# A change to a kernel

A Trainium2 kernel in raw Bass. Each change is traced through the code before it is run; then its result is given, and at the end why.

## The inputs

From the reference program:

~~~python
D_MODEL = 1024
BATCH = 1
SEQ = 256
DEPTH = 2
CONV_CH = 512
CONV_K = 3
GLA_HEADS = 4
GLA_DK = 64
GLA_DV = 128
GLA_KW = GLA_HEADS * GLA_DK
GLA_VW = GLA_HEADS * GLA_DV
GLA_RANK = 16
GLA_TAU = 16.0
GLA_CHUNK = 64
N_BRANCH = 2
IN_SIZES = (CONV_CH, CONV_CH, CONV_CH, GLA_KW, GLA_KW, GLA_VW, GLA_VW, GLA_RANK, D_MODEL, D_MODEL)
IN_COLS = 3 * CONV_CH + 2 * GLA_KW + 2 * GLA_VW + GLA_RANK + 2 * D_MODEL
D_FF = 2816
N_EXPERTS = 8
TOP_K = 2
D_FF_EXPERT = 3584
N_DENSE = (DEPTH + 1) // 2
N_MOE = DEPTH // 2
EPS = 1e-6
kernel_name = "hybrid_conv_gla_moe_block"
_drawn_inputs = setup_inputs
def setup_inputs(seed: int = 0) -> dict:
    key = jax.random.key(seed)
    ks = jax.random.split(key, 24)
    f32 = jnp.float32
    def nrm(k, shape, fan_in):
        return jax.random.normal(k, shape, f32) * (fan_in ** -0.5)
    def gain(k, shape):
        return 1.0 + 0.02 * jax.random.normal(k, shape, f32)
    return {
        "x": jax.random.normal(ks[0], (BATCH, SEQ, D_MODEL), f32),
        "ln1_g": gain(ks[1], (DEPTH, D_MODEL)),
        "w_in": nrm(ks[2], (DEPTH, D_MODEL, IN_COLS), D_MODEL),
        "w_a2": nrm(ks[3], (DEPTH, GLA_RANK, GLA_KW), GLA_RANK),
        "b_a": 0.1 * jax.random.normal(ks[4], (DEPTH, GLA_KW), f32),
        "conv_w": nrm(ks[5], (DEPTH, CONV_K, CONV_CH), CONV_K),
        "gla_norm_g": gain(ks[6], (DEPTH, GLA_DV)),
        "w_branch": nrm(ks[7], (DEPTH, N_BRANCH, CONV_CH, D_MODEL), CONV_CH),
        "w_out": nrm(ks[8], (DEPTH, D_MODEL, D_MODEL), D_MODEL),
        "ln2_g": gain(ks[9], (DEPTH, D_MODEL)),
        "ffn_w_gate": nrm(ks[10], (N_DENSE, D_MODEL, D_FF), D_MODEL),
        "ffn_w_up": nrm(ks[11], (N_DENSE, D_MODEL, D_FF), D_MODEL),
        "ffn_w_down": nrm(ks[12], (N_DENSE, D_FF, D_MODEL), D_FF),
        "w_router": nrm(ks[13], (N_MOE, D_MODEL, N_EXPERTS), D_MODEL),
        "moe_w_gate": nrm(ks[14], (N_MOE, N_EXPERTS, D_MODEL, D_FF_EXPERT), D_MODEL),
        "moe_w_up": nrm(ks[15], (N_MOE, N_EXPERTS, D_MODEL, D_FF_EXPERT), D_MODEL),
        "moe_w_down": nrm(ks[16], (N_MOE, N_EXPERTS, D_FF_EXPERT, D_MODEL), D_FF_EXPERT),
        "final_g": gain(ks[17], (D_MODEL,)),
    }
def setup_inputs(seed=0):
    import zlib
    import numpy as np
    out = dict(_drawn_inputs(seed))
    spreads = {}
    factors = {}
    for name, (base, spread) in spreads.items():
        noise = np.random.default_rng([zlib.crc32(name.encode()), seed]).standard_normal(out[name].shape)
        drawn = base * np.exp(spread * noise) if base else spread * noise
        out[name] = __import__('jax').numpy.asarray(drawn.astype(out[name].dtype))
    for name, factor in factors.items():
        out[name] = (out[name] * factor).astype(out[name].dtype)
    return out
~~~

## The kernel

This version passes the check below. Parts that the changes do not touch are left out, as marked.

~~~python
from contextlib import ExitStack
import numpy as np
import concourse.bass as bass
from concourse import mybir
# ... lines 5 to 10 stand in the diff
P = 128
D = 1024
SEQ = 256
TB = SEQ // P
KT = D // P
# ... lines 16 to 21 left out
DV = 128
# ... lines 23 to 27 left out
L = 64
NCH = SEQ // L
FF = 2816
NE = 8
# ... lines 32 to 36 left out
CHUNK = 2048
PIECE = CHUNK // 2
R = 6
# ... lines 40 to 62 left out
WIDTH = [1024, 1024, 1024, 512]
OFF = [0, 1024, 2048, 3072]
ESTEPS = len(WIDTH)
LAST = ESTEPS - 1
PART = [w // P for w in WIDTH]
G_AT = [0, 16, 40, 64]
U_AT = [8, 24, 48]
D_AT = [32, 56, 72, 80]
HALF = CHUNK // 2
ITEM_HALVES = 84
RM = 21
W_HALVES = 9
MOE_AT = [R * CHUNK + HALF * p for p in range(W_HALVES)] + [CHUNK + HALF * p for p in range(10)] + [0, HALF]
def loaded(n):
    if G_AT[LAST] <= n < D_AT[LAST - 1]:
        return 2 * (n % 2 == 0)
    return 1
SLOTS = 96
GROUPS = SLOTS // 32
# ... lines 82 to 87 stand in the diff
assert sum(WIDTH) == FFE and ITEM_HALVES % RM == 0 and MOE_BASE // 2 % R == MOE_AT[W_HALVES] // CHUNK
K_ID, K_PW = 0, 128
K_BASE = K_PW + HEADS
K_TRI, K_ONE, K_IOTA, K_RESET = (K_BASE + P * n for n in range(4))
K_LVL = K_RESET + SEQ
# ... lines 93 to 100 stand in the diff
    c[:, K_ONE:K_ONE + P] = 1.0
    c[:, K_IOTA:K_IOTA + P] = a[None, :] + 1
    c[:, K_RESET:K_RESET + SEQ] = (np.arange(SEQ) % L != 0)[None, :]
    j, i = (a % L)[:, None], np.arange(L)[None, :]
    for n, m in enumerate(LEVELS):
        c[:, K_LVL + n * L:K_LVL + (n + 1) * L] = (j // (2 * m) == i // (2 * m)) & (i // m % 2 == 1) & (j // m % 2 == 0)
    c[:, K_LVL + NL * L:K_LVL + (NL + 1) * L] = j == i
# ... lines 108 to 113 stand in the diff
    with ExitStack() as ctx:
        def sb(name, shape, dt=F32):
            return ctx.enter_context(nc.sbuf_tensor(name, shape, dt))
        def sem(name):
            return ctx.enter_context(nc.semaphore(name))
        bank = [ctx.enter_context(nc.psum_tensor(f"bank{n}", [P, 512], F32)) for n in range(8)]
        WORK = 16904
        mem = sb("mem", [P, R * CHUNK + WORK])
        def raw(slot, first=0, size=CHUNK):
# ... lines 123 to 127 left out
        const = sb("const", [P, K_END])
        x = sb("x", [P, TB, D])
        gain = sb("gain", [P, D])
        xt_hi = sb("xt_hi", [P, KT, SEQ], F32R)
        xt_lo = sb("xt_lo", [P, KT, SEQ], F32R)
        area = sb("area", [P, 5632], F32R)
        ya_hi, ya_lo = (area[:, n * 1024:(n + 1) * 1024].rearrange("p (b t) -> p b t", b=CB) for n in (0, 1))
        yb_hi, yb_lo = (area[:, n * 1024:(n + 1) * 1024].rearrange("p (b t) -> p b t", b=CB) for n in (2, 3))
# ... lines 136 to 142 stand in the diff
        wr_raw = sb("wr_raw", [P, KT, NE])
        def carve(at, *shape):
            n = int(np.prod(shape))
            flat = mem[:, R * CHUNK + at:R * CHUNK + at + n]
            if len(shape) == 1:
                return flat
            names = "abcd"[:len(shape)]
            spec = f"p ({' '.join(names)}) -> p {' '.join(names)}"
            return flat.rearrange(spec, **dict(zip(names, shape)))
        qT, kT = carve(0, HP, SEQ), carve(512, HP, SEQ)
# ... lines 153 to 163 left out
        bb, zz, la = carve(11272, HP, SEQ), carve(11784, HP, SEQ), carve(12296, HP, SEQ)
        eb = la
        al = carve(10248, SEQ)
        KEPT = WORK - 4096
        assert KEPT >= max(R * CHUNK, 12808)
        hn = carve(KEPT, TB, D)
        gate = carve(KEPT, 2, KT, SEQ)
        sg = carve(KEPT + 2048, 512)
        hf = carve(KEPT + 2560, 2, 512)
        rt = carve(KEPT + 3584, 512)
# ... lines 174 to 179 stand in the diff
            return bank[n][:, :].rearrange("p (g h n) -> p g h n", g=2, h=2)[:, :, h, :]
        def moe_half(n, size=1):
            at = MOE_AT[n % RM]
            return mem[:, at:at + size * HALF]
# ... lines 184 to 188 left out
        rs = sb("rs", [P, TB])
        oss = sb("oss", [P, TB, HEADS])
        ors = sb("ors", [P, TB, HEADS])
        keys = sb("keys", [P, TB, MAX_ITEMS + 1])
        gates = sb("gates", [P, TB, MAX_ITEMS + 1])
        items = sb("items", [P, 1 + MAX_ITEMS], I32)
        ident = const[:, K_ID:K_ID + P]
        ones = const[:, K_ONE:K_ONE + P]
        params_in = sem("params_in")
        base_in, mix_in = sem("base_in"), sem("mix_in")
        x_in = [sem("x_in0"), sem("x_in1")]
        gain_in = sem("gain_in")
        raw_in = [sem(f"raw_in{n}") for n in range(R)]
        moe_in = [sem(f"moe_in{n}") for n in range(RM)]
        half_used = sem("half_used")
        hi_done, lo_done, piece_used = sem("hi_done"), sem("lo_done"), sem("piece_used")
        turned = sem("turned")
        y_full = sem("y_full")
        x_new = sem("x_new")
        sq_done, hn_done = sem("sq_done"), sem("hn_done")
        sq_half, ms_done, rs_done, oms_done, ors_done = (
            sem(n) for n in ("sq_half", "ms_done", "rs_done", "oms_done", "ors_done"))
        th_done, tl_done = sem("th_done"), sem("tl_done")
        dve_step, act_step, pool_step = sem("dve_step"), sem("act_step"), sem("pool_step")
        al_done, z_full, z_read, abs_done, log_done, b_done = (sem(n) for n in (
            "al_done", "z_full", "z_read", "abs_done", "log_done", "b_done"))
        q_done, k_done, v_done, xc_done, silu_done, gate_done, gs_done = (sem(n) for n in (
            "q_done", "k_done", "v_done", "xc_done", "silu_done", "gate_done", "gs_done"))
        eb_done, expo_done, exp_done, qk_done, kd_made, qi_done = (sem(n) for n in (
            "eb_done", "expo_done", "exp_done", "qk_done", "kd_made", "qi_done"))
        kdt_full, kdt_done, inc_full, st_done, sc_full, sc_done, o_full, o_sq, yb_done = (sem(n) for n in (
            "kdt_full", "kdt_done", "inc_full", "st_done", "sc_full", "sc_done", "o_full", "o_sq", "yb_done"))
        o_part = sem("o_part")
        gc_done, pa_done, pb_done = sem("gc_done"), sem("pa_done"), sem("pb_done")
        ya_made, ya_h, ya_l, yt_h, yt_l, mg_made, mg_h, mg_l = (sem(n) for n in (
            "ya_made", "ya_h", "ya_l", "yt_h", "yt_l", "mg_made", "mg_h", "mg_l"))
        sg_done, hf_done, fh_h, fh_l = (sem(n) for n in ("sg_done", "hf_done", "fh_h", "fh_l"))
        wr_h, wr_l, lg_full, dif_done, pex_done, mask_done, rank_full, routed, init_done = (
# ... lines 227 to 234 stand in the diff
        stored = sem("stored")
        def turns(ap, parts=2):
            return ap.rearrange("p (b a) -> p a b", b=parts)
# ... lines 238 to 245 left out
        def unit_read(l, name):
            kind, n = (name, 0) if name in ("alow", "q", "k") else (name[:2], int(name[2:] or 0) if name[:1] != "v" else 0)
# ... lines 248 to 259 left out
        def _(sp):
# ... lines 261 to 269 left out
            def load_gain(n, src):
                if n:
                    sp.wait_ge(hn_done, 4 * n)
                sp.dma_start(gain[:, :], src.partition_broadcast(P)).then_inc(gain_in, 16)
            for t in range(TB):
                sp.dma_start(x[:, t, :], x_d[0, t * P:(t + 1) * P, :]).then_inc(x_in[t], 16)
            sp.dma_start(const[:, 0:K_BASE], const_d[:, 0:K_BASE]).then_inc(base_in, 16)
# ... lines 277 to 282 left out
            sp.dma_start(const[:, K_BASE:K_END], const_d[:, K_BASE:K_END]).then_inc(params_in, 16)
            sp.dma_start(glag[:, :, :], gla_g_d.partition_broadcast(P)).then_inc(params_in, 16)
# ... lines 285 to 320 left out
            def load_item(e, free):
# ... lines 322 to 327 left out
                for s in range(LAST):
                    cols = slice(OFF[s], OFF[s] + WIDTH[s])
# ... lines 330 to 335 left out
                for k in range(0, KT, 2):
                    n = G_AT[LAST] + k
                    free(n + 1)
                    for h, w in enumerate((eg_d, eu_d)):
                        dst = moe_half(n, 2).rearrange("p (k h n) -> p k h n", k=2, h=2)[:, :, h, :]
                        sp.dma_start(dst, kn(w, k, 2, slice(OFF[LAST], FFE))).then_inc(moe_in[n % RM], 16)
# ... lines 342 to 344 left out
            def free_first(n):
                if n < W_HALVES:
                    sp.wait_ge(turned, N_TURNED + 6)
                elif n < RM:
                    sp.wait_ge(lo_done, 2 * (MOE_BASE // 2 - R + (n - W_HALVES) // 2) + 2)
                else:
                    sp.wait_ge(half_used, n - RM + 2)
            load_item(0, free_first)
            with sp.Fori(1, NE) as i:
                load_item(i, lambda n: sp.wait_ge(half_used, ITEM_HALVES * i + n - RM + 2))
            load_gain(4, fin_d)
            sp.wait_ge(routed, 1)
            n_items = sp.value_load(items[0:1, 0:1], min_val=NE, max_val=MAX_ITEMS)
            with sp.If(n_items > NE):
                with sp.Fori(NE, n_items) as i:
                    e = sp.value_load(items[0:1, bass.ds(i + 1, 1)], min_val=0, max_val=NE - 1)
                    load_item(e, lambda n: sp.wait_ge(half_used, ITEM_HALVES * i + n - RM + 2))
            for n in range(2 * TB):
                t, cols = n // 2, slice(512 * (n % 2), 512 * (n % 2) + 512)
                sp.wait_ge(hn_done, 4 * 4 + n + 1)
                sp.dma_start(out_d[0, t * P:(t + 1) * P, cols], hn[:, t, cols]).then_inc(stored, 16)
            sp.wait_ge(stored, 16 * 2 * TB)
        @block.scalar
        def _(act):
            cur = [0]
            chain = [0]
            def step(ins):
                chain[0] += 1
                ins.then_inc(act_step, 1)
                act.wait_ge(act_step, chain[0])
            def split(q, turn=None, used=None):
# ... lines 376 to 383 left out
                nc.scalar.copy(w_hi[:, q % H, :], src).then_inc(hi_done, 1)
# ... lines 385 to 392 left out
            def norm_squares(n, parts, done=0):
                for p in parts:
# ... lines 395 to 400 left out
                    cols = slice(512 * (p % 2), 512 * (p % 2) + 512)
                    nc.scalar.activation(hn[:, p // 2, cols], x[:, p // 2, cols], ACT.Square,
                                         accum_out=ss[:, p:p + 1]).then_inc(sq_done, 1)
# ... lines 404 to 408 left out
            for l in range(DEPTH):
# ... lines 410 to 425 left out
                nc.scalar.copy(halves(kT[:, :, :]), unturned(src[:, :], HP)).then_inc(k_done, 1)
# ... lines 427 to 429 left out
                for n in range(2):
                    after(3 + n)
                    src = full(l, f"v{n}")
                    nc.scalar.copy(halves(v[:, :, 256 * n:256 * n + 256]), unturned(src[:, :], TB)).then_inc(v_done, 1)
                act.wait_ge(b_done, l + 1)
                nc.scalar.activation(eb[:, :, :], bb[:, :, :], ACT.Exp, scale=1.0 / TAU).then_inc(eb_done, 1)
                for n in range(2):
                    after(5 + n)
                    src = full(l, f"xc{n}")
                    nc.scalar.copy(halves(cv[:, 2 * n:2 * n + 2, :]), unturned(src[:, :], 2)).then_inc(xc_done, 1)
# ... lines 440 to 445 left out
                nc.scalar.copy(ya_hi[:, :, :], cv[:, :, :]).then_inc(ya_h, 1)
# ... lines 447 to 472 left out
                for n in range(2):
                    after(23 + n)
                    for m in range(2):
                        act.wait_ge(mg_made, 4 * l + 2 * n + m + 1)
                        kk = 4 * n + 2 * m
                        nc.scalar.copy(xt_hi[:, kk:kk + 2, :], gate[:, 1, kk:kk + 2, :]).then_inc(mg_h, 1)
# ... lines 479 to 484 left out
                if l == 0:
                    act.wait_ge(params_in, 48)
                    nc.scalar.copy(wr_hi[:, :, :], wr_raw[:, :, :]).then_inc(wr_h, 1)
# ... lines 488 to 493 left out
                    nc.scalar.copy(fh_hi[:, 0, :, :], hf[:, 0, :].rearrange("p (k t) -> p k t", k=2)).then_inc(fh_h, 1)
                    with act.Fori(0, (STEPS - 1) // 2) as r:
                        for s in range(2):
                            first = q0 + 4 + 6 * s
# ... lines 498 to 502 left out
                            act.wait_ge(piece_used, 12 * r + first + 2)
# ... lines 504 to 512 left out
            nc.scalar.activation(rt[:, 64:66], rt[:, 66:68], ACT.Exp).then_inc(pex_done, 1)
            def output_split(used):
                act.wait_ge(half_used, used)
                nc.scalar.copy(ys_hi[:, 0:512], bank[4][:, :]).then_inc(ey_h, 1)
                nc.scalar.copy(ys_hi[:, 512:768], bank[5][:, 0:256]).then_inc(ey_h, 1)
            act.wait_ge(routed, 1)
            n_items = act.value_load(items[0:1, 0:1], min_val=NE, max_val=MAX_ITEMS)
            with act.Fori(0, n_items) as i:
                def gate_silu(s):
                    act.wait_ge(half_used, ITEM_HALVES * i + G_AT[s] + 8 + 1)
                    if s:
                        act.wait_ge(ehf_done, 2 * ESTEPS * i + 2 * s)
                    if s < LAST:
                        nc.scalar.activation(msg[:, 0:512], bank[0][:, :], ACT.Silu).then_inc(esg_done, 1)
                        nc.scalar.activation(msg[:, 512:768], bank[1][:, 0:256], ACT.Silu).then_inc(esg_done, 1)
                    else:
                        nc.scalar.activation(msg[:, 0:256].rearrange("p (g n) -> p g n", g=2), mixed(0, 0), ACT.Silu
                                             ).then_inc(esg_done, 1)
# ... lines 531 to 539 stand in the diff
            norm_squares(4, range(4), 4 * n_items)
        @block.vector
        def _(dve):
            cur = [0]
            chain = [0]
            def step(ins):
                chain[0] += 1
                ins.then_inc(dve_step, 1)
                dve.wait_ge(dve_step, chain[0])
# ... lines 549 to 561 left out
            def norm(n, add, between=None):
                def first_square(t):
                    dve.wait_ge(sq_done, 4 * n + 2 * t + 1)
                    nc.vector.tensor_scalar(ms[:, t:t + 1], ss[:, 2 * t:2 * t + 1], 1.0 / D, EPS, ALU.mult, ALU.add
                                            ).then_inc(sq_half, 1)
                def mean_square(t):
                    dve.wait_ge(sq_half, 2 * n + t + 1)
                    dve.wait_ge(sq_done, 4 * n + 2 * t + 2)
                    nc.vector.scalar_tensor_tensor(out=ms[:, t:t + 1], in0=ss[:, 2 * t + 1:2 * t + 2], scalar=1.0 / D,
                                                   in1=ms[:, t:t + 1], op0=ALU.mult, op1=ALU.add).then_inc(ms_done, 1)
                def scaled(p):
                    t, cols = p // 2, slice(512 * (p % 2), 512 * (p % 2) + 512)
                    if p % 2 == 0:
# ... lines 575 to 580 stand in the diff
                add(0)
                add(1)
                first_square(0)
# ... lines 584 to 600 left out
            def residual_add(p, src, n):
                t, cols = p // 2, slice(512 * (p % 2), 512 * (p % 2) + 512)
                own_x = x[:, t, cols].rearrange("p (b a) -> p b a", b=2)
                nc.vector.tensor_tensor(own_x, own_x, unturned(src[:, :])[:, 0, :, :], ALU.add).then_inc(x_new, 1)
            nc.vector.memset(zeros[:, :].bitcast(F32), 0.0).then_inc(init_done, 1)
# ... lines 606 to 608 left out
            for l in range(DEPTH):
# ... lines 610 to 629 left out
                nc.vector.tensor_copy(al[0:RANK, :].rearrange("p (b a) -> p b a", b=2),
                                      unturned(src[0:RANK, 0:SEQ])[:, 0, :, :]).then_inc(al_done, 1)
# ... lines 632 to 641 left out
                nc.vector.scalar_tensor_tensor(out=la[:, :, :], in0=zz[:, :, :], scalar=-1.0, in1=zz[:, :, :],
                                               op0=ALU.mult, op1=ALU.max).then_inc(abs_done, 1)
# ... lines 644 to 655 left out
                for n in range(2):
# ... lines 657 to 659 left out
                    nc.vector.tensor_tensor(halves(u[:, 2 * n:2 * n + 2, 2:SEQ + 2]), unturned(src[:, :], 2),
                                            halves(cv[:, 2 * n:2 * n + 2, :]), ALU.mult).then_inc(gc_done, 1)
# ... lines 662 to 671 left out
                def scores(batch):
                    h, first = batch // 2, 4 * (batch % 2)
# ... lines 674 to 692 left out
                for n in range(2):
# ... lines 694 to 696 left out
                    nc.vector.tensor_tensor(turned_cv, unturned(src[:, :], 2), turned_cv, ALU.mult).then_inc(ya_made, 1)
# ... lines 698 to 721 left out
                for t in range(TB):
# ... lines 723 to 728 left out
                    for h in range(HEADS):
                        cols = slice(h * DV, (h + 1) * DV)
# ... lines 731 to 734 left out
                def branch_a(n):
                    for m in range(2):
# ... lines 737 to 741 left out
                        nc.vector.tensor_tensor(half_gate, half_gate, unturned(src[:, :], 2), ALU.mult).then_inc(pa_done, 1)
# ... lines 743 to 751 left out
                for n in range(2):
                    for m in range(2):
# ... lines 754 to 757 left out
                        nc.vector.tensor_tensor(half_gate, half_gate, unturned(src[:, :], 2), ALU.mult).then_inc(pb_done, 1)
# ... lines 759 to 784 left out
                if l == 0:
                    until(base + MIX_PIECES + H)
                    def hidden(count, s, used):
                        dve.wait_ge(sg_done, count)
                        dve.wait_ge(piece_used, used)
                        nc.vector.tensor_tensor(hf[:, s, :], sg[:, :], bank[1][:, :], ALU.mult).then_inc(hf_done, 1)
                        dve.wait_ge(fh_h, count)
                        nc.vector.tensor_tensor(fh_lo[:, s, :, :], hf[:, s, :].rearrange("p (k t) -> p k t", k=2),
                                                fh_hi[:, s, :, :].bitcast(F32), ALU.subtract).then_inc(fh_l, 1)
# ... lines 794 to 826 left out
            def pick(logits, best, one):
# ... lines 828 to 833 left out
                for t in range(TB):
                    ins = nc.vector.tensor_scalar(one[:, t, :], rev, k1[:, t:t + 1], None, ALU.is_equal)
                step(ins)
            pick(lg, m1, one1)
            step(nc.vector.scalar_tensor_tensor(out=lg, in0=one1, scalar=-3.0e38, in1=lg, op0=ALU.mult, op1=ALU.add))
# ... lines 839 to 841 left out
            dve.wait_ge(rank_full, 1)
            step(nc.vector.tensor_copy(cnt, bank[5][:, TB * NE:TB * NE + NE]))
            nc.vector.scalar_tensor_tensor(out=keys[:, :, 0:NE],
# ... lines 845 to 858 stand in the diff
            step(nc.vector.tensor_tensor_scan(run, const[:, K_ONE:K_ONE + LV * NE], over, 0.0, ALU.mult, ALU.add))
            nc.vector.tensor_copy(fitems[:, 1:1 + NE], const[:, K_EID:K_EID + NE])
            nc.vector.tensor_scalar(fitems[:, 0:1], run[:, LV * NE - 1:LV * NE], float(NE), None, ALU.add)
            for n in range(EXTRA):
                ins = nc.vector.scalar_tensor_tensor(out=sel[:, n, :], in0=run, scalar=float(n + 1), in1=over,
                                                     op0=ALU.is_equal, op1=ALU.mult)
            step(ins)
            step(nc.vector.tensor_reduce(deep, sel[:, :, NE:LV * NE], AX.X, ALU.add))
            def picked(pairs):
# ... lines 868 to 871 left out
                step(ins)
                for n, (_, dst) in enumerate(pairs):
                    ins = nc.vector.tensor_reduce(dst, prod[:, n, :, :], AX.X, ALU.add)
                step(ins)
            picked([(keys[:, t, 0:NE], keys[:, t, NE:NE + EXTRA]) for t in range(TB)]
                   + [(const[:, K_EID:K_EID + NE], fitems[:, 1 + NE:1 + NE + EXTRA])])
            for t in range(TB):
                ins = nc.vector.scalar_tensor_tensor(out=keys[:, t, NE:NE + EXTRA], in0=deep, scalar=-float(SLOTS),
                                                     in1=keys[:, t, NE:NE + EXTRA], op0=ALU.mult, op1=ALU.add)
# ... lines 881 to 892 stand in the diff
                dve.wait_ge(ey_h, count + 2)
                nc.vector.tensor_tensor(ys_lo[:, 512:768], bank[5][:, 0:256], ys_hi[:, 512:768].bitcast(F32), ALU.subtract
                                        ).then_inc(ey_l, 1)
            def residual(n, count, i):
                t, half = n // 2, n % 2
                dve.wait_ge(scat_full, count + 1)
                for q in (2 * half, 2 * half + 1):
                    cols = slice(256 * q, 256 * q + 256)
# ... lines 901 to 907 stand in the diff
            step(nc.vector.tensor_tensor(p2, pex, p1, ALU.mult))
            for t in range(TB):
                ins = nc.vector.tensor_scalar(gates[:, t, 1:1 + NE], one1[:, t, :], p1[:, t:t + 1], None, ALU.mult)
            step(ins)
            for t in range(TB):
                ins = nc.vector.scalar_tensor_tensor(out=gates[:, t, 1:1 + NE], in0=one2[:, t, :], scalar=p2[:, t:t + 1],
# ... lines 914 to 919 stand in the diff
                def hidden(s):
                    used, silu = (U_AT[s] if s < LAST else G_AT[s]) + 8, 2 * ESTEPS * i + 2 * s
                    dve.wait_ge(half_used, ITEM_HALVES * i + used + 1)
                    two, one = WIDTH[s] // 2, WIDTH[s] // 4
                    dve.wait_ge(esg_done, silu + 1)
                    if s < LAST:
                        h = mhf
                        nc.vector.tensor_tensor(h[:, 0:two], msg[:, 0:two], bank[2][:, :], ALU.mult).then_inc(ehf_done, 1)
                    else:
                        h = msg
                        h2 = h[:, 0:two].rearrange("p (g n) -> p g n", g=2)
                        nc.vector.tensor_tensor(h2, h2, mixed(0, 1), ALU.mult).then_inc(ehf_done, 1)
                    dve.wait_ge(esg_done, silu + 2)
                    up = bank[3][:, 0:256] if s < LAST else mixed(1, 1)[:, 0, :]
                    nc.vector.tensor_tensor(h[:, two:two + one], msg[:, two:two + one], up, ALU.mult).then_inc(ehf_done, 1)
                    dve.wait_ge(ehf_done, silu + 1)
                    nc.vector.transpose(eh[s % 2][:, 0:two], h[:, 0:two])
                    dve.wait_ge(ehf_done, silu + 2)
                    nc.vector.transpose(eh[s % 2][:, two:two + one], h[:, two:two + one]).then_inc(eh_done, 1)
                    if s < LAST:
                        dve.wait_ge(eh_done, ESTEPS * i + s + 1)
                output_split(2 * i)
# ... lines 942 to 953 stand in the diff
        def _(pool):
            chain = [0]
            def step(ins):
                chain[0] += 1
                ins.then_inc(pool_step, 1)
                pool.wait_ge(pool_step, chain[0])
# ... lines 960 to 965 left out
            for l in range(DEPTH):
                root(2 * l)
                for h in range(HP):
# ... lines 969 to 986 left out
                    nc.gpsimd.tensor_tensor(kdT[:, h, :], kT[:, h, :], exd[:, NL, :], ALU.mult).then_inc(kd_made, 1)
                    if h == 0:
                        pool.wait_ge(eb_done, l + 1)
                        nc.gpsimd.tensor_tensor(qiT[:, :, :], qT[:, :, :], eb[:, :, :], ALU.mult).then_inc(qi_done, 1)
# ... lines 991 to 1001 left out
                for t in range(TB):
                    g4 = gs[:, t, :].rearrange("p (h n) -> p h n", h=HEADS)
                    ins = nc.gpsimd.tensor_tensor(g4, g4, glag[:, l, :].unsqueeze(1).to_broadcast([P, HEADS, DV]), ALU.mult)
                ins.then_inc(gs_done, 1)
                for t in range(TB):
                    pool.wait_ge(oms_done, TB * l + t + 1)
# ... lines 1008 to 1013 stand in the diff
            def mm(out, lhs, rhs, first=False, last=False):
                return nc.tensor.matmul(out, lhs, rhs, start=first, stop=last, skip_group_check=True)
            def mm3(out, sta, mov, first=False, last=False):
                mm(out, sta[0], mov[0], first)
                mm(out, sta[0], mov[1])
                return mm(out, sta[1], mov[0], False, last)
# ... lines 1020 to 1031 left out
            def norm_transposed(n):
                for t in range(TB):
                    for m in range(4):
                        if m % 2 == 0:
                            pe.wait_ge(hn_done, 4 * n + 2 * t + m // 2 + 1)
# ... lines 1037 to 1072 left out
            for l in range(DEPTH):
# ... lines 1074 to 1094 left out
                def scores(batch):
                    h, first = batch // 2, 4 * (batch % 2)
# ... lines 1097 to 1101 left out
                    for m in range(first, min(first + 4, NL + 1)):
                        for c in range(NCH):
                            for a in range(2):
                                rows = slice(a * DK, (a + 1) * DK)
                                cols = slice(c * L, (c + 1) * L)
# ... lines 1107 to 1150 left out
                for t in range(TB):
                    for head in range(HEADS):
                        for c in range(2):
                            rows = slice(c * L, (c + 1) * L)
                            cols = slice(head * DV, (head + 1) * DV)
# ... lines 1156 to 1171 left out
                def branch(q0, y, first, names, l=l):
                    outs = [claim(l, name) for name in names]
                    for half in range(2):
                        w = pair(piece(q0 + half), lambda a: a.rearrange("p (k n) -> p k n", k=2))
                        for k in range(2):
                            kk = 2 * half + k
                            if first is not None and k == 0:
                                pe.wait_ge(yt_l, first + half + 1)
# ... lines 1180 to 1293 left out
            def strided(w, q):
                return w.rearrange("p (j q r) -> p j q r", q=4, r=32)[:, :, q, :]
            def gather():
                for g in range(GROUPS):
# ... lines 1298 to 1309 stand in the diff
                            at = (g * TB + t) * P
                            for q in range(4):
                                rows = slice(32 * q, 32 * q + 32)
                                ins = mm(bank[4 + q][:, 256 * t:256 * t + 256], perm_t[rows, at:at + P],
                                         ys[rows, 256 * g:256 * g + 256],
                                         t == 0 and ys is ys_hi and g == 0, ys is ys_lo and g == GROUPS - 1)
# ... lines 1316 to 1323 stand in the diff
                loads = [m for m in range(ITEM_HALVES) if m % RM == n % RM for _ in range(loaded(m))]
                if loaded(n):
                    count = sum(m <= n for m in loads)
                    pe.wait_ge(moe_in[n % RM], 16 * len(loads) * i + 16 * count)
                return moe_half(n)
            def wide_unit(i, banks, at, ks):
                for kk in ks:
                    w = half(i, at + kk)
                    for g in range(GROUPS):
                        cols = slice(g % 2 * 256, (g % 2 + 1) * 256)
                        for q in range(4):
                            ins = mm(banks[g // 2][32 * q:32 * q + 32, cols], ex[:, g, kk, :],
                                     strided(w, q), kk == 0 and g % 2 == 0, kk == KT - 1)
                    ins.then_inc(half_used, 1)
            def expert_down(i, s, blocks):
                for n in blocks:
                    w = half(i, D_AT[s] + n)
                    first, last = s == 0 and n == 0, s == LAST and n == PART[s] - 1
                    for g in range(GROUPS):
                        at = 32 * (g * PART[s] + n)
                        cols = slice(g % 2 * 256, (g % 2 + 1) * 256)
                        for q in range(4):
# ... lines 1346 to 1369 stand in the diff
                    pe.wait_ge(ehf_done, 2 * ESTEPS * i + 2 * s)
                    wide_unit(i, up_banks, U_AT[s], range(8))
                    pe.wait_ge(eh_done, ESTEPS * i + s)
                    expert_down(i, s - 1, range(8))
                pe.wait_ge(esg_done, 2 * ESTEPS * i + 2 * LAST)
# ... lines 1375 to 1397 stand in the diff
    from concourse.bass_utils import run_bass_kernel_spmd as _run
    nc = _bacc.Bacc("TRN2", target_bir_lowering=False, num_devices=1, dynamic_dma_scratch_size=1024)
# ... lines 1400 to 1409 stand in the diff
    args.append(nc.dram_tensor("out_0_dram", (1, SEQ, D), F32, kind="ExternalOutput").ap())
    trunk(nc, *args)
    r = _run(nc, [arrays], core_ids=[0])
    return r.results[0]["out_0_dram"]
~~~

## The check

Each version is built for the chip and then run in the instruction-level simulator with its race detector on. The run must end, and the outputs must be finite and agree with the reference within bounds. A version can fail by a data race, a semaphore race, a deadlock, NaN or inf, wrong values, a read of memory that it has not written, or a refusal by the build. The simulator fills memory that was never written with NaN and refuses most reads of bytes that still belong to an earlier tile.

## Change 1, to the kernel above

~~~diff
--- before.py
+++ after.py
@@ -5,6 +5,7 @@
 F32 = mybir.dt.float32
 F32R = mybir.dt.float32r
 I32 = mybir.dt.int32
+F16 = mybir.dt.float16
 ALU = mybir.AluOpType
 ACT = mybir.ActivationFunctionType
 AX = mybir.AxisListType
@@ -82,6 +83,8 @@
 LV = (SEQ - 1) // SLOTS
 EXTRA = (SEQ * TOPK) // (SLOTS + 1)
 MAX_ITEMS = NE + EXTRA
+QUARTERS = 4
+QW = D // QUARTERS
 MIX_BASE = [0, MIX_PIECES + FFN_PIECES]
 FFN_BASE = MIX_PIECES
 MOE_BASE = 2 * MIX_PIECES + FFN_PIECES
@@ -93,8 +96,11 @@
 K_REV = K_LVL + (NL + 1) * L
 K_EID = K_REV + NE
 K_END = K_EID + NE
+K_ROW = K_END
+K_SLOT = K_ROW + SEQ
+K_ALL = K_SLOT + GROUPS
 def constants():
-    c = np.zeros((P, K_END), np.float32)
+    c = np.zeros((P, K_ALL), np.float32)
     a = np.arange(P)
     c[:, K_ID:K_ID + P] = a[:, None] == a[None, :]
     c[:, K_TRI:K_TRI + P] = a[:, None] < a[None, :]
@@ -108,6 +114,8 @@
     c[:, K_REV:K_REV + NE] = NE - np.arange(NE)[None, :]
     c[:, K_EID:K_EID + NE] = np.arange(NE)[None, :]
     c[:, K_PW:K_PW + HEADS] = -0.5
+    c[:, K_ROW:K_ROW + SEQ] = QUARTERS * np.arange(SEQ)[None, :] + a[:, None] // 32
+    c[:, K_SLOT:K_SLOT + GROUPS] = 32 * np.arange(GROUPS)[None, :] + a[:, None] % 32 + 1
     return c
 def trunk(nc, x_d, ln1_d, w_in_d, w_a2_d, small_d, gla_g_d, w_br_d, w_out_d, ln2_d, fg_d, fu_d, fd_d,
           w_r_d, eg_d, eu_d, ed_d, fin_d, const_d, out_d):
@@ -136,7 +144,13 @@
         fh_hi, fh_lo = (area[:, n * 1024:(n + 1) * 1024].rearrange("p (s k t) -> p s k t", s=2, k=2) for n in (0, 1))
         ys_hi, ys_lo = area[:, 0:768], area[:, 768:1536]
         perm_t = area[:, 1536:2304]
-        perm = area[:, 2304:3072].rearrange("p (b g s) -> p b g s", b=TB, g=GROUPS)
+        perm = area[:, 2304:2304 + TB * SLOTS].rearrange("p (b s) -> p b s", b=TB)
+        KEYS = MAX_ITEMS + 1
+        LATE = W_HALVES * HALF + 3 * 768
+        KEY_AT = LATE + SEQ // 2
+        FETCH_AT = KEY_AT + KEYS * SEQ // 2
+        hn_rows = nc.dram_tensor("hn_rows", (SEQ * QUARTERS, QW), F32, kind="Internal").ap()
+        key_cols = nc.dram_tensor("key_cols", (KEYS, SEQ), F16, kind="Internal").ap()
         zeros = sb("zeros", [P, P], F32R)
         wr_hi = sb("wr_hi", [P, KT, NE], F32R)
         wr_lo = sb("wr_lo", [P, KT, NE], F32R)
@@ -174,6 +188,14 @@
         lt = hf[0:NE, 0, 0:SEQ]
         ex = carve(W_HALVES * HALF, GROUPS, KT, 32)
         eh = [carve(W_HALVES * HALF + 768 * n, 768) for n in (1, 2)]
+        key_line = carve(LATE, SEQ // 2)[0:KEYS, :].bitcast(F16)
+        key_rows = carve(KEY_AT, KEYS * SEQ // 2).bitcast(F16).rearrange("p (i t) -> p i t", i=KEYS)
+        fetched = carve(FETCH_AT, GROUPS * QW)
+        slot_const = carve(FETCH_AT + GROUPS * QW, SEQ + GROUPS)
+        row_of, slot_of = slot_const[:, 0:SEQ], slot_const[:, SEQ:SEQ + GROUPS]
+        assert FETCH_AT + GROUPS * QW + SEQ + GROUPS <= KEPT + 2048
+        row_sum, row_f = rt[:, 0:SEQ], rt[:, SEQ:SEQ + GROUPS]
+        row_i = rt[:, SEQ + GROUPS:SEQ + 2 * GROUPS].bitcast(I32)
         msg = carve(KEPT + 2048, 768)
         mhf = carve(KEPT + 2816, 768)
         def mixed(n, h):
@@ -227,8 +249,11 @@
             sem(n) for n in ("wr_h", "wr_l", "lg_full", "dif_done", "pex_done", "mask_done",
                              "rank_full", "routed", "init_done"))
         rank_read, lt_done = sem("rank_read"), sem("lt_done")
-        perm_done, gather_full, ex_done, pt_full, pt_done = (sem(n) for n in (
-            "perm_done", "gather_full", "ex_done", "pt_full", "pt_done"))
+        perm_done, gather_full, ex_done, pt_done = (sem(n) for n in (
+            "perm_done", "gather_full", "ex_done", "pt_done"))
+        keys_turned, keys_copied = sem("keys_turned"), sem("keys_copied")
+        hn_out, keys_out, keys_in, rows_sum, rows_done, fetch_in = (sem(n) for n in (
+            "hn_out", "keys_out", "keys_in", "rows_sum", "rows_done", "fetch_in"))
         esg_done, ehf_done, eh_done = (sem(n) for n in ("esg_done", "ehf_done", "eh_done"))
         ey_h, ey_l, scat_full, scat_done = (sem(n) for n in (
             "ey_h", "ey_l", "scat_full", "scat_done"))
@@ -531,9 +556,6 @@
                         nc.scalar.activation(msg[:, 256:384], mixed(1, 0)[:, 0, :], ACT.Silu).then_inc(esg_done, 1)
                 output_split(ITEM_HALVES * i + 1)
                 gate_silu(0)
-                act.wait_ge(pt_full, i + 1)
-                nc.scalar.copy(perm_t[:, 0:512], bank[6][:, :])
-                nc.scalar.copy(perm_t[:, 512:768], bank[7][:, 0:256]).then_inc(pt_done, 1)
                 for s in range(1, ESTEPS):
                     gate_silu(s)
             output_split(ITEM_HALVES * n_items + 1)
@@ -575,6 +597,16 @@
                         dve.wait_ge(rs_done, 2 * n + t + 1)
                     if p == 0:
                         dve.wait_ge(gain_in, 16 * (n + 1))
+                    if n == 3:
+                        for q in (2 * (p % 2), 2 * (p % 2) + 1):
+                            def quarter(ap, q=q):
+                                return ap.rearrange("p (j q r) -> p j q r", q=QUARTERS, r=32)[:, :, q, :]
+                            ins = nc.vector.scalar_tensor_tensor(
+                                out=hn[:, t, q * QW:(q + 1) * QW].rearrange("p (j r) -> p j r", r=32),
+                                in0=quarter(x[:, t, :]), scalar=rs[:, t:t + 1], in1=quarter(gain[:, :]),
+                                op0=ALU.mult, op1=ALU.mult)
+                        ins.then_inc(hn_done, 1)
+                        return
                     nc.vector.scalar_tensor_tensor(out=hn[:, t, cols], in0=x[:, t, cols], scalar=rs[:, t:t + 1],
                                                    in1=gain[:, cols], op0=ALU.mult, op1=ALU.mult
                                                    ).then_inc(hn_done, 1)
@@ -845,14 +877,10 @@
                                            in0=bank[5][:, 0:TB * NE].rearrange("p (b e) -> p b e", b=TB),
                                            scalar=1.0, in1=mask, op0=ALU.add, op1=ALU.mult).then_inc(rank_read, 1)
             dve.wait_ge(rank_read, 1)
-            def make_perm(i):
-                for t in range(TB):
-                    for g in range(GROUPS):
-                        iota = const[:, K_IOTA + 32 * g:K_IOTA + 32 * g + 32].unsqueeze(1).to_broadcast([P, 4, 32])
-                        ins = nc.vector.tensor_scalar(perm[:, t, g, :].rearrange("p (r s) -> p r s", r=4), iota,
-                                                      keys[:, t, i], None, ALU.is_equal)
-                ins.then_inc(perm_done, 1)
-            make_perm(slice(0, 1))
+            for t in range(TB):
+                ins = nc.vector.tensor_scalar(perm[:, t, :], const[:, K_IOTA:K_IOTA + SLOTS], keys[:, t, 0:1], None,
+                                              ALU.is_equal)
+            ins.then_inc(perm_done, 1)
             for v in range(LV):
                 ins = nc.vector.tensor_scalar(over[:, v * NE:(v + 1) * NE], cnt, float(SLOTS * (v + 1)), None, ALU.is_gt)
             step(ins)
@@ -881,12 +909,24 @@
             step(ins)
             step(nc.vector.tensor_scalar(keys[:, :, NE:NE + EXTRA], keys[:, :, NE:NE + EXTRA], -float(SLOTS), None, ALU.add))
             nc.vector.tensor_copy(items[:, :], fitems).then_inc(routed, 1)
-            def gather_turn(item):
-                flat = ex.rearrange("p g k s -> p (g k s)")
-                dve.wait_ge(gather_full, 2 * item + 1)
-                nc.vector.transpose(flat[:, 0:512], bank[0][:, :])
-                dve.wait_ge(gather_full, 2 * item + 2)
-                nc.vector.transpose(flat[:, 512:768], bank[1][:, 0:256]).then_inc(ex_done, 1)
+            ex_flat = ex.rearrange("p g k s -> p (g k s)")
+            def slot_rows(i):
+                def keys_of(j):
+                    return key_rows[:, bass.ds(j, 1), :].rearrange("p m t -> p (m t)")
+                dve.wait_ge(keys_in, 32)
+                for g in range(GROUPS):
+                    ins = nc.vector.tensor_scalar(perm_t[:, g * SEQ:(g + 1) * SEQ], keys_of(i), slot_of[:, g:g + 1], None,
+                                                  ALU.is_equal)
+                ins.then_inc(pt_done, 1)
+                for g in range(GROUPS):
+                    ins = nc.vector.scalar_tensor_tensor(out=row_sum, in0=keys_of(i + 1), scalar=slot_of[:, g:g + 1],
+                                                         in1=row_of, op0=ALU.is_equal, op1=ALU.mult,
+                                                         accum_out=row_f[:, g:g + 1])
+                    step(ins)
+                nc.vector.tensor_copy(row_i, row_f).then_inc(rows_done, 1)
+            def fetched_turn(i):
+                dve.wait_ge(fetch_in, 16 * GROUPS * i)
+                nc.vector.transpose(ex_flat, fetched).then_inc(ex_done, 1)
             def output_split(count):
                 dve.wait_ge(ey_h, count + 1)
                 nc.vector.tensor_tensor(ys_lo[:, 0:512], bank[4][:, :], ys_hi[:, 0:512].bitcast(F32), ALU.subtract)
@@ -901,7 +941,10 @@
                     ins = nc.vector.scalar_tensor_tensor(out=x[:, t, cols], in0=bank[4 + q][:, 256 * t:256 * t + 256], scalar=gates[:, t, i],
                                                          in1=x[:, t, cols], op0=ALU.mult, op1=ALU.add)
                 ins.then_inc(scat_done, 1)
-            gather_turn(0)
+            dve.wait_ge(gather_full, 1)
+            nc.vector.transpose(ex_flat[:, 0:512], bank[0][:, :])
+            dve.wait_ge(gather_full, 2)
+            nc.vector.transpose(ex_flat[:, 512:768], bank[1][:, 0:256]).then_inc(ex_done, 1)
             dve.wait_ge(pex_done, 1)
             step(nc.vector.tensor_scalar(p1, pex, 1.0, None, ALU.add))
             step(nc.vector.reciprocal(p1, p1))
@@ -914,6 +957,8 @@
                                                      in1=gates[:, t, 1:1 + NE], op0=ALU.mult, op1=ALU.add)
             step(ins)
             picked([(gates[:, t, 1:1 + NE], gates[:, t, 1 + NE:1 + NE + EXTRA]) for t in range(TB)])
+            dve.wait_ge(keys_turned, 1)
+            nc.vector.tensor_copy(key_line, bank[3][0:KEYS, SEQ:2 * SEQ]).then_inc(keys_copied, 1)
             dve.wait_ge(routed, 1)
             n_items = dve.value_load(items[0:1, 0:1], min_val=NE, max_val=MAX_ITEMS)
             with dve.Fori(0, n_items) as i:
@@ -942,12 +987,12 @@
                 for n in range(4):
                     residual(n, i, bass.ds(i, 1))
                 hidden(0)
-                dve.wait_ge(pt_full, i + 1)
-                make_perm(bass.ds(i + 1, 1))
-                for s in range(1, ESTEPS):
+                hidden(1)
+                slot_rows(i)
+                for s in range(2, ESTEPS):
                     hidden(s)
                 with dve.If(n_items > i + 1):
-                    gather_turn(i + 1)
+                    fetched_turn(i + 1)
             output_split(2 * n_items)
             norm(4, lambda p: residual(p, n_items, bass.ds(n_items, 1)))
         @block.gpsimd
@@ -1008,6 +1053,24 @@
                     nc.gpsimd.tensor_tensor(ors[:, t, :], oss[:, t, :], const[:, K_PW:K_PW + HEADS], ALU.pow
                                             ).then_inc(ors_done, 1)
                 root(2 * l + 1)
+            pool.wait_ge(hn_done, 4 * 4)
+            nc.gpsimd.dma_start(hn_rows.rearrange("(t p q) n -> p t (q n)", p=P, q=QUARTERS), hn[:, :, :]
+                                ).then_inc(hn_out, 16)
+            pool.wait_ge(routed, 1)
+            n_items = pool.value_load(items[0:1, 0:1], min_val=NE, max_val=MAX_ITEMS)
+            pool.wait_ge(hn_out, 16)
+            pool.wait_ge(keys_copied, 1)
+            nc.gpsimd.dma_start(key_cols[:, :], key_line).then_inc(keys_out, 16)
+            pool.wait_ge(keys_out, 16)
+            nc.gpsimd.dma_start(key_rows.rearrange("p i t -> p (i t)"),
+                                key_cols.rearrange("i t -> (i t)").partition_broadcast(P)).then_inc(keys_in, 16)
+            nc.gpsimd.dma_start(slot_const, const_d[:, K_ROW:K_ALL]).then_inc(keys_in, 16)
+            with pool.Fori(1, n_items) as i:
+                pool.wait_ge(rows_done, i)
+                for g in range(GROUPS):
+                    nc.gpsimd.indirect_dma_start(fetched[:, g * QW:(g + 1) * QW], None, hn_rows[:, :],
+                                                 bass.IndirectOffsetOnAxis(ap=row_i[:, g:g + 1], axis=0)
+                                                 ).then_inc(fetch_in, 16)
             root(2 * DEPTH)
         @block.tensor
         def _(pe):
@@ -1298,12 +1361,14 @@
                     cols = slice(g % 2 * 256, (g % 2 + 1) * 256)
                     for t in range(TB):
                         for q in range(4):
-                            ins = mm(bank[g // 2][32 * q:32 * q + 32, cols], perm[:, t, g, 0:32].bitcast(F32),
-                                     strided(hn[:, t, :], q), t == 0 and g % 2 == 0, t == TB - 1)
+                            ins = mm(bank[g // 2][32 * q:32 * q + 32, cols],
+                                     perm[:, t, 32 * g:32 * g + 32].bitcast(F32), hn[:, t, q * QW:(q + 1) * QW],
+                                     t == 0 and g % 2 == 0, t == TB - 1)
                     if g:
                         ins.then_inc(gather_full, 1)
             def scatter(ys_count):
                 pe.wait_ge(ey_l, ys_count)
+                pe.wait_ge(pt_done, ys_count - 1)
                 for t in range(TB):
                     for ys in (ys_hi, ys_lo):
                         for g in range(GROUPS):
@@ -1316,8 +1381,9 @@
                 ins.then_inc(scat_full, 1)
             pe.wait_ge(rank_full, 1)
             pe.wait_ge(rank_read, 1)
-            mm(bank[4][:, :], zeros[:, :], zeros[:, 0:1].to_broadcast([P, 512]), True, True)
-            mm(bank[5][:, :], zeros[:, :], zeros[:, 0:1].to_broadcast([P, 512]), True, True).then_inc(half_used, 1)
+            for n in range(4, 8):
+                ins = mm(bank[n][:, :], zeros[:, :], zeros[:, 0:1].to_broadcast([P, 512]), True, True)
+            ins.then_inc(half_used, 1)
             pe.wait_ge(perm_done, 1)
             gather()
             def half(i, n):
@@ -1346,24 +1412,22 @@
                             ins = mm(bank[4 + g // 2][32 * q:32 * q + 32, cols], eh[s % 2][:, at:at + 32],
                                      w[:, q * 256:(q + 1) * 256], first and g % 2 == 0, last)
                     ins.then_inc(half_used, 1)
-            def gather_next(i):
-                pe.wait_ge(perm_done, i + 2)
-                pe.wait_ge(ehf_done, 2 * ESTEPS * (i + 1))
-                gather()
             gate_banks, up_banks = (bank[0], bank[1]), (bank[2], bank[3])
-            def item(i, more, lead):
+            def item(i, lead, first=False):
                 pe.wait_ge(ex_done, i + 1)
+                if not first:
+                    pe.wait_ge(ehf_done, 2 * ESTEPS * i)
                 wide_unit(i, gate_banks, G_AT[0], range(8))
+                if first:
+                    pe.wait_ge(routed, 1)
+                    for t in range(TB):
+                        ins = nc.tensor.transpose(bank[3][0:KEYS, SEQ + t * P:SEQ + (t + 1) * P], keys[:, t, :], ident)
+                    ins.then_inc(keys_turned, 1)
                 wide_unit(i, up_banks, U_AT[0], range(4))
                 if lead:
                     scatter(i + 1)
                 wide_unit(i, up_banks, U_AT[0], range(4, 8))
                 pe.wait_ge(scat_done, 4 * i + 4)
-                for g in range(GROUPS):
-                    for t in range(TB):
-                        k = g * TB + t
-                        ins = nc.tensor.transpose(bank[6 + k // 4][:, k % 4 * P:(k % 4 + 1) * P], perm[:, t, g, :].bitcast(F32), ident)
-                ins.then_inc(pt_full, 1)
                 for s in range(1, LAST):
                     pe.wait_ge(esg_done, 2 * ESTEPS * i + 2 * s)
                     wide_unit(i, gate_banks, G_AT[s], range(8))
@@ -1375,23 +1439,16 @@
                 wide_unit(i, gate_banks, G_AT[LAST], range(8))
                 pe.wait_ge(eh_done, ESTEPS * i + LAST)
                 expert_down(i, LAST - 1, range(8))
-                if more:
-                    gather_next(i)
-                else:
-                    with pe.If(n_items > i + 1):
-                        gather_next(i)
                 pe.wait_ge(eh_done, ESTEPS * i + ESTEPS)
                 expert_down(i, LAST, range(4))
-                pe.wait_ge(pt_done, i + 1)
-            for i in range(NE - 1):
-                item(i, True, True)
+            for i in range(NE):
+                item(i, i > 0, i == 0)
             pe.wait_ge(routed, 1)
             n_items = pe.value_load(items[0:1, 0:1], min_val=NE, max_val=MAX_ITEMS)
-            item(NE - 1, False, True)
             scatter(NE + 1)
             with pe.If(n_items > NE):
                 with pe.Fori(NE, n_items) as i:
-                    item(i, False, False)
+                    item(i, False)
                     scatter(i + 2)
 def kernel(**inputs):
     import concourse.bacc as _bacc
@@ -1400,10 +1457,12 @@
     a = {name: np.ascontiguousarray(value) for name, value in inputs.items()}
     taps = a["conv_w"].transpose(0, 2, 1).reshape(DEPTH, CB, P, TAPS).transpose(0, 2, 1, 3).reshape(DEPTH, P, CB * TAPS)
     bias = a["b_a"].reshape(DEPTH, HP, P).transpose(0, 2, 1)
+    by_quarter = a["w_router"].reshape(a["w_router"].shape[0], KT, QUARTERS, 32, NE).transpose(0, 2, 1, 3, 4)
+    w_router = np.ascontiguousarray(by_quarter.reshape(a["w_router"].shape))
     feed = [("x", a["x"]), ("ln1", a["ln1_g"]), ("w_in", a["w_in"]), ("w_a2", a["w_a2"]),
             ("small", np.ascontiguousarray(np.concatenate([taps, bias], axis=2))), ("gla_g", a["gla_norm_g"]),
             ("w_br", a["w_branch"]), ("w_out", a["w_out"]), ("ln2", a["ln2_g"]), ("fg", a["ffn_w_gate"]),
-            ("fu", a["ffn_w_up"]), ("fd", a["ffn_w_down"]), ("w_r", a["w_router"]), ("eg", a["moe_w_gate"]),
+            ("fu", a["ffn_w_up"]), ("fd", a["ffn_w_down"]), ("w_r", w_router), ("eg", a["moe_w_gate"]),
             ("eu", a["moe_w_up"]), ("ed", a["moe_w_down"]), ("fin", a["final_g"]), ("const", constants())]
     arrays = {f"in_{name}_dram": value for name, value in feed}
     args = [nc.dram_tensor(name, value.shape, F32, kind="ExternalInput").ap() for name, value in arrays.items()]
~~~

### Trace

1. The diff, in order.
- F16, `QUARTERS=4`, `QW=256`, `K_ROW`, `K_SLOT` and `K_ALL` add two constant tables.
- `perm` shrinks to [P, 2, 96]. New views `key_line`, `key_rows`, `fetched`, `slot_const`, `row_sum`, `row_f` and `row_i`, and DRAM `hn_rows` and `key_cols`.
- `pt_full` goes. `keys_turned`, `keys_copied`, `hn_out`, `keys_out`, `keys_in`, `rows_sum`, `rows_done` and `fetch_in` come.
- ACT no longer copies banks 6 and 7 into `perm_t`.
- DVE: norm 3 writes `hn` by quarters; `make_perm` becomes a single build; `slot_rows`, `fetched_turn` and a `key_line` copy from bank 3 are added.
- Pool: DMAs through DRAM and an indirect fetch per item.
- PE: `gather` uses the quarter layout; banks 4 to 7 are zeroed; `gather_next` and the perm transposes go; keys are transposed into bank 3; `item` gets new arguments, and the calls become `item(i, i > 0, i == 0)`.
- Host: `w_router` rows are permuted.

2. Space in `mem`. EXTRA = 512 // 97 = 5, MAX_ITEMS = 13, KEYS = 14. LATE = 9216 + 2304 = 11520, KEY_AT = 11648, FETCH_AT = 11648 + 1792 = 13440. `fetched` ends at 14208 and `slot_const` at 14467. KEPT = 16904 - 4096 = 12808, so the assert compares 14467 with 14856 and holds. These views overlay `hn` (12808 to 14856). Is `hn` still read when they are filled? Pool waits `hn_out` 16 for its own read. It also waits `keys_copied`, which follows `keys_turned`, a PE instruction issued after `gather()`; the Trainium skill's TensorE page states that matmuls complete in program order. That overlay is ordered.

3. Quarter layout. `hn` column q*256 + 32j + r holds feature 128j + 32q + r. The router rows are reshaped (KT, 4, 32) and moved to (4, KT, 32), the same order. `strided(hn, q)` formerly chose exactly that set, so `gather` gives the same product. `scaled(0)` now reads from both halves of `x[:, 0, :]`; its `rs_done` wait descends from `sq_done` for both halves of that t, so both halves are final.

4. Fetch layout. `hn_rows` row = 4*token + q, `row_of` = 4*token + p//32, `slot_of` = 32g + p%32 + 1. Partition 32q + s, column block g receives quarter q of the token in slot 32g + s, as banks 0 and 1 did. An empty slot sums to row 0, finite, and its `perm_t` column is zero. Keys are small integers, exact in fp16. `perm_t` column g*256 + token equals `at=(g*TB+t)*P` plus the token's offset in its t block. The values agree.

5. `fetched` and `row_i` reuse. Pool waits `rows_done >= i`. For i=1 that is `slot_rows(0)`, and `fetched_turn(1)` waits `fetch_in` 48. The next `slot_rows(1)` comes after that wait, so `row_i` is free. With i=12, `keys_of(13)` is the last of 14 rows, in bounds.

6. `step` inside `slot_rows`. The body is traced once inside `dve.Fori(0, n_items)`. With chain value C beforehand, the waits are `dve_step >= C+1, C+2, C+3`. Trip 0 is ordered. At trip 1 the semaphore already stands at C+3, so all three waits pass at once, and `nc.vector.tensor_copy(row_i, row_f)` has no wait for the last `accum_out`. The VectorE page of the Trainium skill says the drain does not make a same-engine read-after-write safe. That is a data race, met only if trip 1 is reached.

7. The key transposes. PE writes `bank[3][0:KEYS, SEQ + t*P ...]`, increments `keys_turned`, and goes straight to `wide_unit(i, up_banks, U_AT[0], range(4))`. For g=2 this writes `bank[3]` columns 0 to 255 on every quadrant. DVE reads bank 3 partitions 0 to 13, columns 256 to 511, after `keys_turned`. Does PE wait for `keys_copied`? Only Pool waits it. The bytes are disjoint, but bank and quadrant 0 are shared and nothing orders them; the skill's PSUM page makes this a possible collision. In time, the bank 2 groups come first: g=0 and g=1 are 8 matmuls before bank 3 is written. A DVE already waiting would probably have finished its one 256-column copy. The bank hazard is possible, not inevitable by timing.

8. The item 0 handshake. Formerly `item(i, True, True)` had `lead` true at i=0, so `scatter(1)` ran in item 0. The call is now `item(0, False, True)`, and `if lead: scatter(i + 1)` is skipped. PE then reaches `pe.wait_ge(scat_done, 4 * i + 4)`, that is 4.

9. Who raises `scat_done`? DVE's `residual`, in loop trip 0. Its wait is `dve.wait_ge(scat_full, count + 1)` with count = i = 0, so it needs `scat_full >= 1`. The line `ins.then_inc(scat_full, 1)` is the last of `scatter`. Does the new zeroing of banks 4 to 7 stand in for it? Its increment is `.then_inc(half_used, 1)` only. `residual` keeps its wait, as the diff leaves that line alone.

10. Can DVE get as far as this wait? `output_split(0)` needs `ey_h` 1 and 2; ACT gives them after `half_used >= 1`, which the zero matmuls raise. `ex_done` reaches 1 from the initial transposes. `keys_turned` is raised before the up units. So DVE enters `residual(0, 0, ...)` and stops at `scat_full >= 1`, value 0. PE stops at `scat_done >= 4`, value 0. The first possible scatter is in item 1, behind that PE wait. This is a closed cycle.

11. Totals confirm it. Before: scatters for items 0 to 7 plus `scatter(NE + 1)` make 9, and with n_items=8 the final `residual(p, n_items, ...)` needs 9. Now the static calls make 7 + 1 = 8. A left-out line raising `scat_full` would have had to exist already, as a surplus in the passing version; no printed line has one.

12. The rest. ACT completes `gate_silu(0)` only after DVE and PE units that precede the block, then waits `half_used` for step 1. Pool waits `rows_done` 1, which comes from `slot_rows(0)`, after the blocked `residual`. SP runs out of free halves. No engine can break the cycle. The `step` fault of step 6 is never reached.

13. Weighing. The hang in item 0 is certain on every schedule. The shared bank 3 access comes a little earlier in item 0 and could be reported first if bank sharing is judged by ordering alone; its bytes do not overlap and the timing probably keeps it apart. The stale `step` waits come only in trip 1. The forecast is a deadlock: DVE on `scat_full >= 1`, PE on `scat_done >= 4`.

Verdict before the run: it deadlocks (chance of passing: 3 in 100).

### Result

The version failed with a data race.

~~~text
PsumBankConflict: PSUM bank conflict (core 0): DVE READ(bank3) and the earlier PE WRITE(bank3) both use PSUM bank 3, partitions 0-31, and nothing orders them: the earlier instruction is PE instruction #4458 and engine DVE is only synchronized with PE instructions through #4449.
Prior Instruction I-7453 :  PE Matmult out=[dt.float32@bank3_set:[[512, 32], [1, 256]]] in=[dt.float32@mem_set+20480:[[29192, 128], [128, 8], [1, 32]], dt.float32@mem_set+22016:[[29192, 128], [1, 32]]] start_tensor_calc=True stop_tensor_calc=False tile_size=(128, 32) tile_position=(0, 0) 
Current Instruction I-3138 : DVE TensorCopy wait:S[keys_turned]>=1 out=[dt.float16@mem_set+47616:[[58384, 14], [1, 256]]] in=[dt.float32@bank3_set+256:[[512, 14], [1, 256]]]  update:S[keys_copied]++1
~~~

## Trying a fix

Step 7 names it: PE #4458 is the g=2 up matmul writing bank3, and DVE's `key_line` copy is synchronized only through #4449, `keys_turned`. PE must wait for `keys_copied`. The same patch mends steps 6 and 8: per-trip `rows_sum` counts, and a first `scat_full` from the zeroing.

~~~diff
--- before.py
+++ after.py
@@ -923,5 +923,6 @@
                                                          in1=row_of, op0=ALU.is_equal, op1=ALU.mult,
                                                          accum_out=row_f[:, g:g + 1])
-                    step(ins)
+                    ins.then_inc(rows_sum, 1)
+                    dve.wait_ge(rows_sum, GROUPS * i + g + 1)
                 nc.vector.tensor_copy(row_i, row_f).then_inc(rows_done, 1)
             def fetched_turn(i):
@@ -1384,5 +1385,7 @@
             for n in range(4, 8):
                 ins = mm(bank[n][:, :], zeros[:, :], zeros[:, 0:1].to_broadcast([P, 512]), True, True)
-            ins.then_inc(half_used, 1)
+                if n == 5:
+                    ins.then_inc(half_used, 1)
+            ins.then_inc(scat_full, 1)
             pe.wait_ge(perm_done, 1)
             gather()
@@ -1424,4 +1427,5 @@
                         ins = nc.tensor.transpose(bank[3][0:KEYS, SEQ + t * P:SEQ + (t + 1) * P], keys[:, t, :], ident)
                     ins.then_inc(keys_turned, 1)
+                    pe.wait_ge(keys_copied, 1)
                 wide_unit(i, up_banks, U_AT[0], range(4))
                 if lead:
~~~

PE enters the up unit only after DVE has left bank 3, and nothing before that copy needs the up unit. `scat_full` becomes 1 + 7 + 1 = 9, as the last `residual` needs with eight items; its first count covers all four zeroed banks. `rows_sum` advances by three each trip. The remaining risk is in code that has not yet run: the `accum_out` sum, the indirect fetch and reuse of the overlaid space. A pass is likely, not sure. Chance of passing: 77 in 100.

The patched version passed the check.

The run confirms that the three edits together pass; none was tested alone, and the patched version was not run on a chip. The wait for `keys_copied` cures the bank fault by ordering DVE's read before the up unit. PE holds all of item 0's up units until the copy, although only their g=2 matmuls write bank 3.

## Why change 1 failed

Accesses to PSUM by different engines have to be ordered by bank and quadrant, not by address; the message and the PSUM page that step 7 names both rest on this. Before the change, the printed item loop read bank 3 only in `hidden`, and PE's `ehf_done` waits held its next write. The new copy had no such return wait. On a chip, overlapping accesses of this kind raise `PSUM_COLLISION` and can read wrong data, even at disjoint columns; whether they overlap depends on timing.

The trace in hindsight. Step 7 named the exact pair, and step 13 then ranked it away on step 7's unchecked estimate of timing: "A DVE already waiting would probably have finished its one 256-column copy". After raising `ex_done`, DVE still runs the `pex_done` wait, several `step` calls, the gates and `picked` before it reaches `keys_turned`. The copy also precedes `dve.Fori`, hence the `residual` wait where the forecast hang lies, so this pair is met first. Step 4 has a slip that changes nothing: slots lie on the partitions of `perm_t`, so an empty slot has a zero row in its block, not a zero column.

The hang of steps 8 to 11 follows from the printed code, but the check stopped before it. The patched version supplies the missing count with `ins.then_inc(scat_full, 1)` after the zero matmuls. The stale `dve_step` waits of step 6 are likewise real by reading and were not shown by a run. The patched version replaces them with `dve.wait_ge(rows_sum, GROUPS * i + g + 1)`, whose threshold grows with the trip.

To carry over. When a change makes two different engines access one PSUM bank and quadrant, even at different columns, find the wait, or the chain of waits through other engines, that orders the two accesses. Look in both directions: the read after the write, and the next write after the read. If nothing orders them, count the pair as a fault, whatever the estimate of timing.
